# A change to a kernel

A Trainium2 kernel in raw Bass. Each change is traced through the code before it is run; then its result is given, and at the end why.

## The inputs

From the reference program:

~~~python
D_MODEL = 1024
BATCH = 1
SEQ = 256
DEPTH = 2
HEAD_DIM = 64
N_HEADS = D_MODEL // HEAD_DIM
N_HEADS_A = N_HEADS // 2
N_KV_A = N_HEADS_A // 4
N_HEADS_B = N_HEADS - N_HEADS_A
D_FF = 4 * D_MODEL
GRID_W = 64
AXIAL_THETA = 10000.0
ROPE_THETA = 500000.0
ROPE_DIM = HEAD_DIM // 4
BLOCK_Q = 128
DILATED_PATTERNS = ((128, 1), (512, 4), (2048, 16))
NORM_EPS = 1e-6
NEG_INF = -1e30
QA_W = N_HEADS_A * HEAD_DIM
KVA_W = N_KV_A * HEAD_DIM
QB_W = N_HEADS_B * HEAD_DIM
IN_W = QA_W + 2 * KVA_W + 3 * QB_W
MIX_W = QA_W + QB_W
D_A = D_MODEL // 2
HEAD_A = 64
N_HEADS_A_2 = D_A // HEAD_A
LORA_DECAY = 64
LORA_ICLR = 64
LORA_GATE = 128
N_DIR = 2
C_RWKV = 3 * D_A + N_DIR * LORA_DECAY + N_DIR * LORA_ICLR + LORA_GATE
RWKV_SPLITS = [D_A, 2 * D_A, 3 * D_A, 3 * D_A + N_DIR * LORA_DECAY,
               3 * D_A + N_DIR * LORA_DECAY + N_DIR * LORA_ICLR]
DECAY_SCALE = math.exp(-0.5)
GN_EPS = 64e-5
HEAD_B = 64
D_B = D_MODEL // 2
N_HEADS_B_2 = D_B // (2 * HEAD_B)
def setup_inputs(seed=0):
    out = dict(first_inputs(seed))
    for name, value in second_inputs(seed + 1).items():
        if name != "x":
            out[name + "_2"] = value
    return out
def setup_inputs(seed=0):
    import zlib
    import numpy as np
    out = dict(_drawn_inputs(seed))
    spreads = {}
    factors = {'q_norm': 4.014,
     'k_norm': 4.505,
     'out_norm_b': 2.768,
     'norm_ffn1_2': 4.372,
     'ln_x_g_2': 23.565,
     'ln_x_b_2': 21.74,
     'q_gain_2': 8.0,
     'k_gain_2': 8.0,
     'subln_g_2': 15.478,
     'norm_ffn2_2': 5.373}
    for name, (base, spread) in spreads.items():
        noise = np.random.default_rng([zlib.crc32(name.encode()), seed]).standard_normal(out[name].shape)
        drawn = base * np.exp(spread * noise) if base else spread * noise
        out[name] = __import__('jax').numpy.asarray(drawn.astype(out[name].dtype))
    for name, factor in factors.items():
        out[name] = (out[name] * factor).astype(out[name].dtype)
    return out
~~~

## The kernel

This version passes the check below. Parts that the changes do not touch are left out, as marked.

~~~python
from contextlib import ExitStack
import concourse.bass as bass
from concourse import mybir
F32 = mybir.dt.float32
ALU = mybir.AluOpType
ACT = mybir.ActivationFunctionType
AX = mybir.AxisListType
P = 128
S = 256
D = 1024
DT = D // P
NORM_EPS = 1e-6
BANK = 512
SLOT = 4096
class Core:
    def __init__(self, nc, ctx):
        self.nc = nc
        self.psum = ctx.enter_context(nc.psum_tensor("psum", [P, 8, BANK], F32))
        self.slots = [ctx.enter_context(nc.sbuf_tensor(f"weight_slot{s}", [P, SLOT], F32)) for s in range(2)]
        self.xT = ctx.enter_context(nc.sbuf_tensor("xT", [P, DT, S], F32))
        self.hT = ctx.enter_context(nc.sbuf_tensor("hT", [P, DT, S], F32))
        self.scratch = ctx.enter_context(nc.sbuf_tensor("scratch", [P, 2 * DT, S], F32))
        self.sq, self.root = self.scratch[:, 0:DT, :], self.scratch[:, DT:2 * DT, :]
        self.rstd = ctx.enter_context(nc.sbuf_tensor("rstd", [P, S], F32))[:, :]
        self.square_sum = ctx.enter_context(nc.sbuf_tensor("square_sum", [P, S], F32))[:, :]
        self.eps = ctx.enter_context(nc.sbuf_tensor("eps", [P, 4], F32))
        self.used = []
    def sem(self, name):
        s = self.nc.alloc_semaphore(name)
        self.used.append(s)
        return s
# ... lines 32 to 47 left out
def in_pairs(eng, n_chunks, first_slot, chunk, unrolled=0, after=0):
    pairs = n_chunks // 2
    begin, looped = after // 2, max(pairs - unrolled - after // 2, 0)
    def one(c, turn, place):
        chunk(c, turn, (first_slot + place) % 2)
    if looped > 1:
        with eng.Fori(0, looped) as i:
            one(2 * i + 2 * begin, i + begin, 0)
            one(2 * i + 2 * begin + 1, i + begin, 1)
        begin += looped
    for i in range(begin, pairs):
        one(2 * i, i, 0)
        one(2 * i + 1, i, 1)
# ... lines 61 to 67 stand in the diff
        self.landed = [core.sem(f"{name}_landed{s}") for s in range(2)]
# ... lines 69 to 77 stand in the diff
            sp.dma_start(dst, src).then_inc(self.landed[slot], 16)
    def prefetch(self, sp):
# ... lines 80 to 152 stand in the diff
    squared_dve = core.sem(f"{name}_squared_dve")
    summed = core.sem(f"{name}_summed")
    rooted = core.sem(f"{name}_rooted")
    inverted = core.sem(f"{name}_inverted")
    sq, root = core.sq, core.root
    n = len(groups)
    with nc.Block() as block:
        @block.sync
        def _(sp):
            if loads is not None:
                loads(sp)
        @block.gpsimd
        def _(pool):
            if beside is not None:
                beside.pool(pool, 4)
        @block.scalar
        def _(act):
            for g in groups:
                a, b = g[0], g[(len(g) - 1) // 2]
                act.activation(sq[:, a - groups[0][0]:b + 1 - groups[0][0], :], src[:, a:b + 1, :],
                               ACT.Square).then_inc(squared_act, 1)
            if beside is not None:
                beside.act(act, 2)
            for i in range(n):
                act.wait_ge(summed, i + 1)
                act.activation(root[:, i, :], core.psum[:, i, 0:S], ACT.Sqrt, bias=core.eps[:, 0:1],
                               scale=1.0 / width).then_inc(rooted, 1)
            if beside is not None:
                beside.act(act, 2)
        @block.tensor
        def _(pe):
# ... lines 184 to 186 left out
            for i, g in enumerate(groups):
# ... lines 188 to 195 left out
                last.then_inc(summed, 1)
# ... lines 197 to 199 left out
        def _(dve):
            for g in groups:
                if len(g) > 1:
                    a, b = g[(len(g) - 1) // 2 + 1], g[-1]
                    dve.tensor_tensor(sq[:, a - groups[0][0]:b + 1 - groups[0][0], :], src[:, a:b + 1, :],
                                      src[:, a:b + 1, :], ALU.mult).then_inc(squared_dve, 1)
            for i, g in enumerate(groups):
                dve.wait_ge(rooted, i + 1)
                dve.reciprocal(root[:, i, :], root[:, i, :]).then_inc(inverted, 1)
                dve.wait_ge(inverted, i + 1)
                for t in g:
                    dve.scalar_tensor_tensor(dst[:, t, :], src[:, t, :], gains(t), root[:, i, :],
                                             ALU.mult, ALU.mult)
def open_layer(core, name, load_params, gain, first_stream, later=(), at_hand=()):
    nc = core.nc
    landed = core.sem(f"{name}_landed")
    with nc.Block() as block:
        @block.sync
        def _(sp):
            for dst, src in load_params:
                sp.dma_start(dst, src).then_inc(landed, 16)
            first_stream.prefetch(sp)
            for dst, src, sem in later:
                sp.dma_start(dst, src).then_inc(sem, 16)
            sp.wait_ge(landed, 16 * len(load_params))
            for sem, value in at_hand:
                sp.wait_ge(sem, value)
        @block.scalar
        def _(act):
            act.activation(core.sq[:, :, :], core.xT[:], ACT.Square)
        @block.vector
        def _(dve):
            dve.wait_ge(landed, 16 * len(load_params))
            for t in range(DT):
                dve.tensor_scalar(core.hT[:, t, :], core.xT[:, t, :], gain[:, t:t + 1], None, ALU.mult)
def scaled_tiles(core, dst, n_tiles, extra=None):
    def dve_chunk(dve, c, turn, slot, banks, ready, act_done):
        for j in range(n_tiles):
            ready(j)
            last = dve.tensor_tensor(dst[:, bass.ds(c * n_tiles + j, 1), :], banks[j].unsqueeze(1),
                                     core.rstd.unsqueeze(1), ALU.mult)
        if extra is not None:
            extra(dve, c)
        return last
    return dve_chunk
def adding(core, name, n_tiles, scale, gain=None):
    if gain is None:
        def dve_chunk(dve, c, turn, slot, banks, ready, act_done):
            for j in range(n_tiles):
                ready(j)
                at = core.xT[:, bass.ds(c * n_tiles + j, 1), :]
                last = dve.scalar_tensor_tensor(at, banks[j].unsqueeze(1), scale, at, ALU.mult, ALU.add)
            return last
        return {"act_chunk": None, "dve_chunk": dve_chunk}, None
    added = core.sem(f"{name}_added")
    summed = core.sem(f"{name}_squares_summed")
    def opening(dve):
        dve.memset(core.square_sum, 0.0).then_inc(summed, 1)
    def dve_chunk(dve, c, turn, slot, banks, ready, act_done):
        for j in range(n_tiles):
            ready(j)
            at = core.xT[:, bass.ds(c * n_tiles + j, 1), :]
            dve.scalar_tensor_tensor(at, banks[j].unsqueeze(1), scale, at, ALU.mult, ALU.add).then_inc(added, 1)
        for j in range(n_tiles):
            dve.wait_ge(added, c * n_tiles + j + 1)
            last = dve.tensor_scalar(core.hT[:, bass.ds(c * n_tiles + j, 1), :],
                                     core.xT[:, bass.ds(c * n_tiles + j, 1), :],
                                     gain[:, bass.ds(c * n_tiles + j, 1)], None, ALU.mult)
        for j in range(n_tiles):
            dve.wait_ge(act_done, n_tiles * turn + j + 1)
            dve.wait_ge(summed, c * n_tiles + j + 1)
            dve.tensor_tensor(core.square_sum, core.square_sum, core.sq[:, slot * n_tiles + j, :], ALU.add)\
               .then_inc(summed, 1)
        return last
    def act_chunk(act, c, turn, slot, banks, ready, act_done):
        for j in range(n_tiles):
            act.wait_ge(added, c * n_tiles + j + 1)
            act.activation(core.sq[:, slot * n_tiles + j, :].unsqueeze(1),
                           core.xT[:, bass.ds(c * n_tiles + j, 1), :], ACT.Square).then_inc(act_done, 1)
    return {"act_chunk": act_chunk, "dve_chunk": dve_chunk}, opening
def plain_stream(core, name, weight, layer, k_tiles, n_chunks, cols, src, act_chunk=None, dve_chunk=None, **options):
    view = weight.rearrange("l (k p) n -> l p k n", p=P)
    def slot_view(s):
        return core.slots[s][:, 0:k_tiles * cols].rearrange("p (k n) -> p k n", n=cols)
    def load(c, s):
        return [(slot_view(s), view[layer, :, :, bass.ts(c, cols)])]
    def tiles(s):
        return [[(slot_view(s)[:, k, j * P:(j + 1) * P], src[:, k, :]) for k in range(k_tiles)]
                for j in range(cols // P)]
    return Stream(core, name, n_chunks, load, tiles, act_chunk, dve_chunk, **options)
class Background:
    def __init__(self, core, name, first_slot, n_chunks, load, pieces):
        self.core, self.first_slot, self.load, self.pieces, self.n_chunks = core, first_slot, load, pieces, n_chunks
        self.landed = [core.sem(f"{name}_landed{s}") for s in range(2)]
        self.made, self.copied, self.scaled = (core.sem(f"{name}_{x}") for x in ("made", "copied", "scaled"))
        self.n_loads = len(load(0, 0))
        self.at = {"pe": 0, "act": 0, "pool": 0}
    def issue(self, sp, c, slot):
        for dst, src in self.load(c, slot):
            sp.dma_start(dst, src).then_inc(self.landed[slot], 16)
    def release_slot(self, sp, c):
        sp.wait_ge(self.made, max(i for i, piece in enumerate(self.pieces) if piece[0] == c - 2) + 1)
    def reload(self, sp, c):
        self.release_slot(sp, c)
        self.issue(sp, c, (self.first_slot + c) % 2)
    def pe(self, pe, n):
        for i in range(self.at["pe"], self.at["pe"] + n):
            c, products, _ = self.pieces[i]
            slot = (self.first_slot + c) % 2
            if i == 0 or self.pieces[i - 1][0] != c:
                pe.wait_ge(self.landed[slot], 16 * self.n_loads * (c // 2 + 1))
            if i >= 2:
                pe.wait_ge(self.copied, i - 1)
            products = products(slot)
# ... lines 314 to 323 left out
    def pool(self, pool, n):
        for i in range(self.at["pool"], self.at["pool"] + n):
            out = self.pieces[i][2]
            pool.wait_ge(self.copied, i + 1)
            pool.tensor_tensor(out, out, self.core.rstd, ALU.mult).then_inc(self.scaled, 1)
        self.at["pool"] += n
HD = 64
A_TILES = range(0, 5)
VA_TILE = 5
QB_TILE, KB_TILE, VB_TILE = 6, 10, 14
PROJ_TILES = 18
def window_projection(core, w_in, layer, proj, first_slot):
# ... lines 336 to 338 left out
    def load(c, s):
        first = (QB_TILE + 4 * c) * P
        return [(slot_view(s), view[layer, :, :, first:first + 4 * P])]
    def products(j):
# ... lines 343 to 345 left out
def rope_stage(core, proj, values, k_swapped, cst, beside, next_stream):
# ... lines 347 to 355 left out
    tiles = [(t, "A", t < 4) for t in A_TILES] + [(t, "B", t < KB_TILE) for t in range(QB_TILE, VB_TILE)]
# ... lines 357 to 359 left out
        def _(sp):
            for c in range(2):
                beside.release_slot(sp, 3 + c)
                next_stream.issue(sp, c, (next_stream.first_slot + c) % 2)
# ... lines 364 to 396 left out
        def _(act):
            def store(i):
                act.wait_ge(turned, i + 1)
                act.activation(values[:, :, i * P:(i + 1) * P],
                               core.psum[:, 4 + i % 2, 0:S].rearrange("p (k c) -> p k c", k=2),
                               ACT.Copy).then_inc(stored, 1)
            beside.act(act, 6)
            store(0)
            act.wait_ge(keys_swapped, 1)
            act.activation(k_swapped[:, :], core.psum[:, 5, 0:S], ACT.Copy).then_inc(keys_copied, 1)
            beside.act(act, 2)
            for i in range(1, len(v_tiles)):
                store(i)
# ... lines 410 to 425 left out
        def _(dve):
            for i, (t, kind, is_q) in enumerate(tiles):
                sin = cst[f"sin{kind}{'q' if is_q else 'k'}"]
                dve.wait_ge(swapped, i + 1)
                if i >= 2:
                    dve.wait_ge(rotated, i - 1)
                dve.tensor_tensor(core.root[:, i % 2, :], core.psum[:, i % 4, 0:S], sin, ALU.mult)\
                   .then_inc(by_sin, 1)
                dve.wait_ge(by_sin, i + 1)
                dve.wait_ge(by_cos, i + 1)
                dve.tensor_tensor(proj[:, t, :], proj[:, t, :], core.root[:, i % 2, :], ALU.add)\
                   .then_inc(rotated, 1)
def attention_stage(core, proj, values, k_swapped, yT, cst, work):
# ... lines 439 to 444 left out
    inverted = core.sem("att_inverted")
# ... lines 446 to 467 left out
    def before(h):
        return sum(is_biased(i) for i in range(h + 1))
    with nc.Block() as block:
# ... lines 471 to 529 left out
        def _(dve):
# ... lines 531 to 534 left out
            def peak(h):
# ... lines 536 to 539 left out
                if is_biased(h):
                    dve.tensor_tensor(biased_s[:, h % DEEP, :, :], scores, cst["window"], ALU.add)\
                       .then_inc(biased, 1)
                    dve.wait_ge(biased, before(h))
                    scores = biased_s[:, h % DEEP, :, :]
                dve.tensor_reduce(negmax[:, h % DEEP, :], scores, AX.X, ALU.max, negate=True).then_inc(maxed, 1)
            def normalize(h):
                dve.wait_ge(exped, 2 * (h + 1))
                dve.reciprocal(sums[:, h % DEEP, :], sums[:, h % DEEP, :]).then_inc(inverted, 1)
                dve.wait_ge(inverted, h + 1)
# ... lines 550 to 560 left out
class Pack:
    def __init__(self):
        self.at, self.width = {}, 0
# ... lines 564 to 581 left out
def first_block(core, layers, w):
    nc = core.nc
    ctx = ExitStack()
    with ctx:
        def sb(name, shape):
            return ctx.enter_context(nc.sbuf_tensor(name, shape, F32))
# ... lines 588 to 594 left out
        core.ones = cst["ones"]
        proj = sb("proj", [P, PROJ_TILES, S])
        yT = sb("yT", [P, DT, S])
        uT = sb("uT", [P, 32, S])
# ... lines 599 to 609 left out
            def _(sp):
                sp.dma_start(core.xT[:], w["x"]).then_inc(x_landed, 16)
                sp.dma_start(consts[:], w["first_consts"]).then_inc(start_loads, 16)
                sp.dma_start(final[:], w["final_norm"]).then_inc(start_loads, 16)
                sp.wait_ge(x_landed, 16)
            @block.vector
            def _(dve):
                dve.memset(core.eps[:, 0:1], NORM_EPS)
                dve.memset(core.eps[:, 1:2], GN_EPS)
        share = core.second_consts.shape[1] // layers
        assert share * layers == core.second_consts.shape[1]
        with nc.Fori(0, layers) as layer:
            def relu_scaled(dve, c, turn, slot, banks, ready, act_done):
                for j in range(4):
                    ready(j)
                    if j == 0:
                        dve.wait_ge(squared[slot], turn + 1)
                    last = dve.scalar_tensor_tensor(relu[:, slot, j, :], banks[j], 0.0, core.rstd, ALU.max, ALU.mult)
# ... lines 628 to 630 left out
            def squares(act, c, turn, slot, banks, ready, act_done):
                for j in range(4):
                    if j < 3:
                        act.wait_ge(scaled[slot], 3 * turn + j + 1)
                    else:
                        act.wait_ge(up.evacuated[slot], turn + 2)
                    last = act.activation(uT[:, bass.ds(c * 4 + j, 1), :], relu[:, slot, j, :].unsqueeze(1),
                                          ACT.Square)
                last.then_inc(squared[slot], 1)
            scaled = [core.sem(f"up_scaled{s}") for s in range(2)]
            squared = [core.sem(f"up_squared{s}") for s in range(2)]
            def up_opening(dve):
                for s in range(2):
                    dve.sem_inc(squared[s], 1)
            out_adds, out_opening = adding(core, "out", 2, 1.0, par["norm2"])
            down_adds, _ = adding(core, "down", 1, 1.0)
            project = plain_stream(core, "proj", w["w_in"][:, :, 0:QB_TILE * P], layer, DT, 2, 384, core.hT,
                                   dve_chunk=scaled_tiles(core, proj, 3))
# ... lines 649 to 655 stand in the diff
                         core.second_landed)], [(start_loads, 32)])
            project.run(then=window_project, squares=[core.sq[:, t, :] for t in range(DT)])
            norm_stage(core, "qk_norm", proj, proj,
                       lambda t: par["q_norm" if t < 4 else "k_norm"][:, 0:1],
                       [[t] for t in A_TILES], cst["head_ones"], HD, lambda sp: window_project.reload(sp, 2),
                       window_project)
            rope_stage(core, proj, values, k_swapped, cst, window_project, out)
# ... lines 663 to 671 stand in the diff
        core.close_layer()
        core.release()
F2 = 2816
F2T = F2 // P
G_DIRS = 2
R_TILE, K_TILE, V_TILE, DW_TILE, DA_TILE, DG_TILE = 0, 4, 8, 12, 13, 14
DQ_TILE, DK_TILE, DV_TILE = 15, 19, 23
# ... lines 679 to 684 left out
def second_params():
    p = Pack()
    for name, n in (("norm_ffn1", DT), ("norm_mix", DT), ("norm_ffn2", DT), ("mu", 15), ("w0", 8), ("a0", 8),
# ... lines 688 to 691 left out
def second_consts():
    p = Pack()
    for name, n in (("ident", P), ("ones", P), ("head_ones", P), ("alibi", 4 * 2 * S), ("keep", 2 * 2 * P),
# ... lines 695 to 697 left out
def swiglu_streams(core, name, w_gate_up, w_down, layer, uT, work, gain=None):
    view = w_gate_up.rearrange("l (k p) (b n) -> l p k b n", p=P, b=2)
    gated = core.sem(name + "_gated")
    scaled = core.sem(name + "_scaled")
    def slot_view(s):
        return core.slots[s][:].rearrange("p (k b n) -> p k b n", k=DT, b=2)
    def load(c, s):
        return [(slot_view(s)[:, :, b, :], view[layer, :, :, b, bass.ts(c, 256)]) for b in range(2)]
    def tiles(s):
        return [[(slot_view(s)[:, k, b, j * P:(j + 1) * P], core.hT[:, k, :]) for k in range(DT)]
                for j in range(2) for b in range(2)]
    def act_chunk(act, c, turn, slot, banks, ready, act_done):
        for j in range(2):
            act.wait_ge(scaled, 2 * c + j + 1)
            act.activation(work[:, slot, 2 + j, :], work[:, slot, j, :], ACT.Sigmoid).then_inc(act_done, 1)
    def dve_chunk(dve, c, turn, slot, banks, ready, act_done):
        gate, sigmoid = work[:, slot, 0:2, :], work[:, slot, 2:4, :]
        up = core.sq[:, 2 * slot:2 * slot + 2, :]
        for j in range(2):
            ready(2 * j)
            dve.tensor_tensor(gate[:, j, :], banks[2 * j], core.rstd, ALU.mult).then_inc(scaled, 1)
            ready(2 * j + 1)
            last = dve.tensor_tensor(up[:, j, :], banks[2 * j + 1], core.rstd, ALU.mult)
            if j == 0:
                last.then_inc(gated, 1)
            dve.wait_ge(act_done, 2 * turn + j + 1)
            dve.tensor_tensor(gate[:, j, :], gate[:, j, :], sigmoid[:, j, :], ALU.mult).then_inc(gated, 1)
            dve.wait_ge(gated, 3 * c + 2 + j)
            dve.tensor_tensor(uT[:, bass.ds(c * 2 + j, 1), :], gate[:, j, :].unsqueeze(1),
# ... lines 727 to 733 stand in the diff
    HEADS = 4
    QK_NORM, TURN_V, LAMBDA, HEAD, OUT_NORM = 0, 11, 15, 18, 38
    BEATS = OUT_NORM + 7
    def __init__(self, core, pT, oT, cst, par, b):
        self.core, self.pT, self.oT, self.cst, self.par, self.b = core, pT, oT, cst, par, b
        self.squared = core.sem("diff_squared")
        self.summed = core.sem("diff_summed")
        self.rooted = core.sem("diff_rooted")
        self.inverted = core.sem("diff_inverted")
# ... lines 743 to 772 left out
    def pe(self, pe, k):
        core, b = self.core, self.b
        item = self.norm_item(k, 1)
        if item:
            n, _, _, matrix, _ = item
            pe.wait_ge(self.squared, n + 1)
            if n >= 2:
                pe.wait_ge(self.rooted, n - 1)
            pe.matmul(core.psum[:, 6 + n % 2, 0:S], matrix, core.square_sum, start=True, stop=True)\
              .then_inc(self.summed, 1)
        j = k - self.TURN_V
        if 0 <= j < self.HEADS:
            pe.wait_ge(self.rooted, 8)
# ... lines 786 to 823 left out
    def act(self, act, k):
        core, b = self.core, self.b
        item = self.norm_item(k, 0)
        if item:
            n, src, _, _, _ = item
            if n >= 1:
                act.wait_ge(self.summed, n)
            if n >= 8:
                act.wait_ge(self.stored, 2 * self.HEADS)
            act.activation(core.square_sum, src, ACT.Square).then_inc(self.squared, 1)
        item = self.norm_item(k, 2)
        if item:
            n, _, _, _, width = item
            act.wait_ge(self.summed, n + 1)
            if n >= 2:
                act.wait_ge(self.normed, n - 1)
            act.activation(b["root"][:, n % 2, :], core.psum[:, 6 + n % 2, 0:S], ACT.Sqrt, bias=core.eps[:, 0:1],
                           scale=1.0 / width).then_inc(self.rooted, 1)
# ... lines 842 to 851 left out
        if part == 1:
            for m in range(2):
                act.wait_ge(self.maxed, 2 * j + m + 1)
                for qt in range(2):
                    act.activation(b["probs"][:, m, qt, :], b["probs"][:, m, qt, :], ACT.Exp,
                                   bias=b["negmax"][:, m, qt:qt + 1],
# ... lines 858 to 867 left out
    def dve(self, dve, k):
        core, b, par, lam = self.core, self.b, self.par, self.b["lam"]
        item = self.norm_item(k, 3)
        if item:
            n, src, gain, _, _ = item
            root = b["root"][:, n % 2, :]
            dve.wait_ge(self.rooted, n + 1)
            dve.reciprocal(root, root).then_inc(self.inverted, 1)
            dve.wait_ge(self.inverted, n + 1)
# ... lines 877 to 900 left out
        if part == 2:
# ... lines 902 to 904 left out
            dve.reciprocal(sums[:, :, :], sums[:, :, :]).then_inc(self.sums_ready, 1)
# ... lines 906 to 916 left out
def token_mixer(core, pT, mixed, mu):
    step = core.sem("shift_steps")
    n_steps = [0]
    def mix(dve, part):
        a, b = 5 * part, 5 * part + 5
        def then(ins):
# ... lines 923 to 935 left out
def diff_projection(core, w_in, layer, pT, first_slot):
# ... lines 937 to 939 left out
    def load(c, s):
        first = (DQ_TILE + 4 * c) * P
        return [(slot_view(s), view[layer, :, :, first:first + 4 * P])]
    def products(j):
# ... lines 944 to 946 left out
def scan_inputs_stage(core, pT, b, cst, par, mix, beside):
# ... lines 948 to 963 left out
    with nc.Block() as block:
# ... lines 965 to 992 left out
        def _(sp):
            beside.reload(sp, 2)
        @block.gpsimd
        def _(pool):
            beside.pool(pool, 4)
            pool.wait_ge(scanned, 1)
            pool.tensor_tensor(b["decay"][:, :, :, :], b["sum"][:, :, :, :], b["decay"][:, :, :, :], ALU.subtract)
            beside.pool(pool, 4)
        @block.scalar
        def _(act):
# ... lines 1003 to 1005 left out
            for i, (kind, g, n) in enumerate(items):
                beside.act(act, pieces_at.get(i, 0))
                if i == 16:
                    act.wait_ge(mixed, 2)
                    for n_k in range(4):
                        key, gain = pT[:, K_TILE + n_k, :], par["k_k"][:, n_k:n_k + 1]
                        act.activation(core.sq[:, n_k, :], key, ACT.Square, scale=gain).then_inc(keyed, 1)
                        act.activation(b["kk"][:, n_k, :], key, ACT.Copy, scale=gain).then_inc(keyed, 1)
# ... lines 1014 to 1017 left out
                else:
                    dst, bias = (b["decay"], par["w0"]) if kind == "decay" else (b["rate"], par["a0"])
# ... lines 1020 to 1068 left out
def scan_operands_stage(core, pT, b, cst, beside):
# ... lines 1070 to 1086 left out
    BANKS = 6
    with nc.Block() as block:
        @block.gpsimd
        def _(pool):
            for g in range(2):
                pool.wait_ge(exped, 3 * g + 3)
                pool.tensor_tensor(b["key"][:, g], b["key"][:, g], b["sum"][:, g], ALU.mult).then_inc(keys_fed, 1)
            beside.pool(pool, 4)
# ... lines 1095 to 1150 left out
def chunk_stage(core, b, cst, bufs, diff):
# ... lines 1152 to 1187 left out
    with nc.Block() as block:
        @block.tensor
        def _(pe):
# ... lines 1191 to 1197 left out
            for rnd, (tt, j) in enumerate(rounds):
                for at, name in enumerate(steps):
                    for g in range(2):
# ... lines 1201 to 1221 left out
                        elif name == "turn":
                            for q in range(4):
                                product(b["key"], tt, j, g, q, 3 * g + q % 2)
                            pe.wait_ge(dve_took, count(by_dve, "products", rnd, g))
# ... lines 1226 to 1314 left out
        def _(dve):
            n_steps = [0]
            def then(ins):
# ... lines 1318 to 1356 left out
def state_stage(core, b, cst, par, oT, gates, next_stream):
# ... lines 1358 to 1365 left out
    rooted = core.sem("outputs_rooted")
# ... lines 1367 to 1373 left out
    with nc.Block() as block:
        @block.sync
        def _(sp):
            for c in range(2):
                gates.issue(sp, c, (gates.first_slot + c) % 2)
            for c in range(2, gates.n_chunks):
                gates.reload(sp, c)
            for c in range(2):
                gates.release_slot(sp, gates.n_chunks + c)
                next_stream.issue(sp, c, (next_stream.first_slot + c) % 2)
        @block.gpsimd
        def _(pool):
            gates.pool(pool, N_GATES)
        @block.tensor
        def _(pe):
# ... lines 1389 to 1409 left out
            for turn, (src, first, sem) in enumerate(((y, 2, mean_made), (y2, 4, var_made))):
# ... lines 1411 to 1418 left out
        def _(act):
            gates.act(act, 3)
            act.wait_ge(var_made, 1)
            act.activation(rt, bank4(4), ACT.Sqrt, bias=core.eps[:, 1:2], scale=1.0 / HD).then_inc(rooted, 1)
            gates.act(act, 4)
            for i in range(0, N_GATES, 4):
# ... lines 1425 to 1429 left out
                tiles = b["gates"][i // DT][:, i % DT:i % DT + 4, :]
                act.activation(tiles, tiles, ACT.Sigmoid)
        @block.vector
        def _(dve):
            n_steps = [0]
            def then(ins):
# ... lines 1436 to 1456 left out
            dve.wait_ge(rooted, 1)
# ... lines 1458 to 1464 left out
            dve.tensor_tensor(oT, yc, b["gate"][:, :, :], ALU.mult)
N_GATES = 2 * DT
def gate_products(core, w_in, layer, gates):
# ... lines 1468 to 1470 left out
    def load(c, s):
        first = (PT + 4 * c) * P
        return [(slot_view(s), view[layer, :, :, first:first + 4 * P])]
    def products(j):
        return lambda s: [(slot_view(s)[:, k, j * P:(j + 1) * P], core.hT[:, k, :]) for k in range(DT)]
    return Background(core, "gates", 0, N_GATES // 4, load,
                      [(i // 4, products(i % 4), gates[i // DT][:, i % DT, :]) for i in range(N_GATES)])
def merge_stream(core, layer, w, oaT, obT, gates, mergedT, tmp):
# ... lines 1479 to 1481 left out
    def load(c, s):
        return [(slot_view(s)[:, x], branch[layer, :, x, :, bass.ts(c, 2 * P)]) for x in range(2)]
    def tiles(s):
        return [[(slot_view(s)[:, x, k, j * P:(j + 1) * P], (oaT, obT)[x][:, k, :]) for k in range(4)]
                for j in range(2) for x in range(2)]
    gated = core.sem("merge_gated")
    def dve_chunk(dve, c, turn, slot, banks, ready, act_done):
        for j in range(2):
            for x in range(2):
                ready(2 * j + x)
                dve.tensor_tensor(tmp[:, slot, 2 * j + x, :].unsqueeze(1), banks[2 * j + x].unsqueeze(1),
                                  gates[x][:, bass.ds(c * 2 + j, 1), :], ALU.mult).then_inc(gated, 1)
        for j in range(2):
            dve.wait_ge(gated, 4 * c + 2 * j + 2)
# ... lines 1496 to 1502 stand in the diff
    with ctx:
        def sb(name, shape):
            return ctx.enter_context(nc.sbuf_tensor(name, shape, F32))
        cpack, ppack = second_consts(), second_params()
        consts = core.second_consts
        params = sb("second_parameters", [P, ppack.width])
        lam_work = sb("lam_work", [P, 8])
        cst = {n: cpack.of(consts, n) for n in cpack.at}
        par = {n: ppack.of(params, n) for n in ppack.at}
        core.ones = cst["ones"]
# ... lines 1513 to 1516 left out
        b = {"decay": eight(hidden[:, 0:8, :]), "sum": eight(hidden[:, 8:16, :]), "incl": eight(hidden[:, 16:24, :]),
             "rate": sb("rate", [P, 2, 4, S]), "key": sb("key", [P, 2, 4, S]), "ar": sb("ar", [P, 2, 2, 4, S]),
             "kk": sb("kk", [P, 4, S]), "bonus": sb("bonus", [P, 4, S]), "gate": sb("gate", [P, 4, S])}
# ... lines 1520 to 1557 left out
            def _(sp):
                sp.wait_ge(core.second_landed, 16 * layers)
        with nc.Fori(0, layers) as layer:
            params_landed, lams_landed = core.sem("second_params_rest_landed"), core.sem("lambda_init_landed")
# ... lines 1562 to 1565 left out
            ffn1_up, ffn1_down, ffn1_opening = swiglu_streams(
                core, "ffn1", w["ffn1_in_2"], w["ffn1_out_2"], layer, hidden, work, par["norm_mix"])
            project = plain_stream(core, "proj2", w["w_in_2"][:, :, 0:DQ_TILE * P], layer, DT, 5, 384, core.hT,
                                   dve_chunk=scaled_tiles(core, pT, 3, mix_between),
                                   first_slot=ffn1_down.next_slot, unrolled=2)
            diff_project = diff_projection(core, w["w_in_2"], layer, pT, project.next_slot)
            gates = gate_products(core, w["w_in_2"], layer, b["gates"])
            merge = merge_stream(core, layer, w, oaT, obT, b["gates"], mergedT, work)
            out_adds, out_opening = adding(core, "out2", 2, 1.0, par["norm_ffn2"])
            out = plain_stream(core, "out2", w["w_out_2"], layer, DT, 4, 256, mergedT, **out_adds)
            ffn2_up, ffn2_down, _ = swiglu_streams(
                core, "ffn2", w["ffn2_in_2"], w["ffn2_out_2"], layer, hidden, work)
            open_layer(core, "second_params",
# ... lines 1579 to 1595 stand in the diff
    import numpy as np
    a = np.asarray(a)
    return np.ascontiguousarray(a.reshape(a.shape[:-1] + (-1, P)).swapaxes(-1, -2))
def _first_constants():
    import numpy as np
    pack = first_consts()
    out = np.zeros((P, pack.width), np.float32)
    put = lambda name, a: out.__setitem__((slice(None), slice(*np.cumsum(pack.at[name]))), a)
    p = np.arange(P)
    put("ident", np.eye(P))
    put("ones", 1.0)
# ... lines 1607 to 1620 left out
    for q, scale in (("q", HD ** -0.5), ("k", 1.0)):
# ... lines 1622 to 1627 left out
    bias = np.where(count > 0, np.log(np.maximum(count, 1)), -1e30)
    put("window", bias.reshape(2, P, S).transpose(1, 0, 2).reshape(P, 2 * S))
    return out
def _second_constants():
# ... lines 1632 to 1641 left out
    bias = -slopes[:, None, None] * np.abs(t[:, None] - t[None, :]).astype(np.float32)
# ... lines 1643 to 1684 left out
def build_program(nc, w, out):
    layers = w["w_in"].shape[0]
    with ExitStack() as ctx:
        core = Core(nc, ctx)
        core.second_consts = ctx.enter_context(nc.sbuf_tensor("second_constants", [P, second_consts().width], F32))
        core.second_landed = nc.alloc_semaphore("second_constants_landed")
        first_block(core, layers, w)
        second_block(core, layers, w)
        written = nc.alloc_semaphore("output_written")
        with nc.Block() as block:
            @block.sync
            def _(sp):
                sp.dma_start(out, core.xT[:]).then_inc(written, 16)
                sp.wait_ge(written, 16)
# ... lines 1699 to 1710 left out
~~~

## The check

Each version is built for the chip and then run in the instruction-level simulator with its race detector on. The run must end, and the outputs must be finite and agree with the reference within bounds. A version can fail by a data race, a semaphore race, a deadlock, NaN or inf, wrong values, a read of memory that it has not written, or a refusal by the build. The simulator fills memory that was never written with NaN and refuses most reads of bytes that still belong to an earlier tile. The race detector takes semaphore waits and drains, with what follows from them, as order. Queue order serves between TensorE's matmuls and transposes, except in the row-tile case below; on another engine it does not order a compute instruction's write after an earlier compute instruction's read, whatever the distance. It also counts as data races, when nothing orders them, two engines on one PSUM bank and 32-partition quadrant, reads included; two matmuls from different row tiles of one tiling mode into one bank and quadrant; and two Pool instructions in which different Q7 cores both read or both write the same 16 partitions, the cores being counted from each operand's start partition. A wait on an engine's compute instruction covers its earlier compute instructions. Most reads of SBUF or PSUM bytes last written under another tensor's name are refused, padding included.

## Change 1, to the kernel above

~~~diff
--- before.py
+++ after.py
@@ -61,7 +61,8 @@
     if n_chunks % 2:
         one(n_chunks - 1, pairs, 0)
 class Stream:
-    def __init__(self, core, name, n_chunks, load, tiles, act_chunk, dve_chunk, first_slot=0, unrolled=0):
+    def __init__(self, core, name, n_chunks, load, tiles, act_chunk, dve_chunk, first_slot=0, unrolled=0,
+                 results=None, written=None):
         self.core, self.n_chunks, self.load, self.tiles = core, n_chunks, load, tiles
         self.act_chunk, self.dve_chunk = act_chunk, dve_chunk
         self.first_slot, self.unrolled = first_slot, unrolled
@@ -69,9 +70,10 @@
         self.ready = [core.sem(f"{name}_ready{s}") for s in range(2)]
         self.act_done = [core.sem(f"{name}_act_done{s}") for s in range(2)]
         self.evacuated = [core.sem(f"{name}_evacuated{s}") for s in range(2)]
-        self.name = name
         self.n_tiles = len(tiles(0))
         self.n_loads = len(load(0, 0))
+        self.name = name
+        self.results, self.written = results or self.n_tiles, written
         self.next_slot = (first_slot + n_chunks) % 2
     def issue(self, sp, c, slot):
         for dst, src in self.load(c, slot):
@@ -80,73 +82,110 @@
         for c in range(2):
             self.issue(sp, c, (self.first_slot + c) % 2)
     def banks(self, slot):
-        return [self.core.psum[:, slot * self.n_tiles + j, 0:S] for j in range(self.n_tiles)]
+        return [self.core.psum[:, slot * 4 + j, 0:S] for j in range(self.n_tiles)]
+    def uses(self, slot):
+        return (self.n_chunks + (slot == self.first_slot)) // 2
+    def wait_written(self, eng, slot):
+        eng.wait_ge(self.evacuated[slot], self.uses(slot) + 1)
+        if self.written is not None:
+            eng.wait_ge(self.written[slot], self.uses(slot) + 1)
     def run(self, then=None, squares=None, opening=None, arrived=None):
+        run_streams(self.core, [(self, dict(squares=squares, opening=opening, arrived=arrived))], then)
+    def sync_part(self, sp, then, arrived):
+        def chunk(c, turn, slot):
+            sp.wait_ge(self.ready[slot], self.n_tiles * (turn + 1))
+            self.issue(sp, c, slot)
+        in_pairs(sp, self.n_chunks, self.first_slot, chunk, self.unrolled, after=2)
+        if then is not None:
+            for c in range(2):
+                slot = (then.first_slot + c) % 2
+                sp.wait_ge(self.ready[slot], self.n_tiles * (self.uses(slot) + 1))
+                then.issue(sp, c, slot)
+        if arrived is not None:
+            sp.wait_ge(arrived, 16)
+    def tensor_part(self, pe, before, squares):
         core, n_tiles = self.core, self.n_tiles
-        landed, ready, act_done, evacuated = self.landed, self.ready, self.act_done, self.evacuated
-        second_slot = 1 - self.first_slot
+        for s in range(2):
+            pe.sem_inc(self.ready[s], n_tiles)
+        def sum_squares():
+            for k, sq in enumerate(squares):
+                last = pe.matmul(self.sum_bank, core.ones, sq, start=(k == 0), stop=(k == len(squares) - 1))
+            last.then_inc(self.summed, 1)
+        def chunk(c, turn, slot, late=None):
+            pe.wait_ge(self.landed[slot], 16 * self.n_loads * (turn + 1))
+            pe.wait_ge(self.evacuated[slot], turn + 1)
+            for j, (bank, products) in enumerate(zip(self.banks(slot), self.tiles(slot))):
+                for k, (lhsT, rhs) in enumerate(products):
+                    if late is not None and j == 0 and k == len(products) - late:
+                        before.wait_written(pe, 1 - slot)
+                        if squares is not None:
+                            sum_squares()
+                    last = pe.matmul(bank, lhsT, rhs, start=(k == 0), stop=(k == len(products) - 1))
+                last.then_inc(self.ready[slot], 1)
+        if before is None:
+            if squares is not None:
+                sum_squares()
+            in_pairs(pe, self.n_chunks, self.first_slot, chunk, self.unrolled)
+        else:
+            before.wait_written(pe, self.first_slot)
+            pe.sem_inc(self.evacuated[self.first_slot], 1)
+            chunk(0, 0, self.first_slot, late=before.results)
+            chunk(1, 0, 1 - self.first_slot)
+            in_pairs(pe, self.n_chunks, self.first_slot, chunk, self.unrolled, after=2)
+    def scalar_part(self, act, squares):
+        core = self.core
         if squares is not None:
-            summed, rooted, inverted = (core.sem(f"{self.name}_{x}") for x in ("summed", "rooted", "inverted"))
-        sum_bank = core.psum[:, 7 if second_slot else n_tiles - 1, 0:S]
-        shape = (self.n_chunks, self.first_slot)
-        def uses(slot):
-            return (self.n_chunks + (slot == self.first_slot)) // 2
-        with core.nc.Block() as block:
-            @block.sync
-            def _(sp):
-                def chunk(c, turn, slot):
-                    sp.wait_ge(ready[slot], n_tiles * (turn + 1))
-                    self.issue(sp, c, slot)
-                in_pairs(sp, *shape, chunk, self.unrolled, after=2)
-                if then is not None:
-                    for c in range(2):
-                        slot = (then.first_slot + c) % 2
-                        sp.wait_ge(ready[slot], n_tiles * (uses(slot) + 1))
-                        then.issue(sp, c, slot)
-                if arrived is not None:
-                    sp.wait_ge(arrived, 16)
-            @block.tensor
-            def _(pe):
-                for s in range(2):
-                    pe.sem_inc(ready[s], n_tiles)
-                if squares is not None:
-                    for k, sq in enumerate(squares):
-                        last = pe.matmul(sum_bank, core.ones, sq, start=(k == 0), stop=(k == len(squares) - 1))
-                    last.then_inc(summed, 1)
-                def chunk(c, turn, slot):
-                    pe.wait_ge(landed[slot], 16 * self.n_loads * (turn + 1))
-                    pe.wait_ge(evacuated[slot], turn + 1)
-                    for bank, products in zip(self.banks(slot), self.tiles(slot)):
-                        for k, (lhsT, rhs) in enumerate(products):
-                            last = pe.matmul(bank, lhsT, rhs, start=(k == 0), stop=(k == len(products) - 1))
-                        last.then_inc(ready[slot], 1)
-                in_pairs(pe, *shape, chunk, self.unrolled)
-            @block.scalar
-            def _(act):
-                if squares is not None:
-                    act.wait_ge(summed, 1)
-                    act.activation(core.rstd, sum_bank, ACT.Sqrt, bias=core.eps[:, 0:1], scale=1.0 / D)\
-                       .then_inc(rooted, 1)
-                def chunk(c, turn, slot):
-                    self.act_chunk(act, c, turn, slot, self.banks(slot),
-                                   lambda j: act.wait_ge(ready[slot], n_tiles * (turn + 1) + j + 1), act_done[slot])
-                if self.act_chunk is not None:
-                    in_pairs(act, *shape, chunk, self.unrolled)
-            @block.vector
-            def _(dve):
-                dve.sem_inc(evacuated[self.first_slot], 1)
-                if opening is not None:
-                    opening(dve)
-                if squares is not None:
-                    dve.wait_ge(rooted, 1)
-                    dve.reciprocal(core.rstd, core.rstd).then_inc(inverted, 1)
-                    dve.wait_ge(inverted, 1)
-                dve.sem_inc(evacuated[second_slot], 1)
-                def chunk(c, turn, slot):
-                    self.dve_chunk(dve, c, turn, slot, self.banks(slot),
-                                   lambda j: dve.wait_ge(ready[slot], n_tiles * (turn + 1) + j + 1),
-                                   act_done[slot]).then_inc(evacuated[slot], 1)
-                in_pairs(dve, *shape, chunk, self.unrolled)
+            act.wait_ge(self.summed, 1)
+            act.activation(core.rstd, self.sum_bank, ACT.Sqrt, bias=core.eps[:, 0:1], scale=1.0 / D)\
+               .then_inc(self.rooted, 1)
+        def chunk(c, turn, slot):
+            self.act_chunk(act, c, turn, slot, self.banks(slot),
+                           lambda j: act.wait_ge(self.ready[slot], self.n_tiles * (turn + 1) + j + 1),
+                           self.act_done[slot])
+        if self.act_chunk is not None:
+            in_pairs(act, self.n_chunks, self.first_slot, chunk, self.unrolled)
+    def vector_part(self, dve, before, squares, opening):
+        core = self.core
+        if before is None:
+            dve.sem_inc(self.evacuated[self.first_slot], 1)
+        if opening is not None:
+            opening(dve)
+        if squares is not None:
+            dve.wait_ge(self.rooted, 1)
+            dve.reciprocal(core.rstd, core.rstd).then_inc(self.inverted, 1)
+            dve.wait_ge(self.inverted, 1)
+        dve.sem_inc(self.evacuated[1 - self.first_slot], 1)
+        def chunk(c, turn, slot):
+            self.dve_chunk(dve, c, turn, slot, self.banks(slot),
+                           lambda j: dve.wait_ge(self.ready[slot], self.n_tiles * (turn + 1) + j + 1),
+                           self.act_done[slot]).then_inc(self.evacuated[slot], 1)
+        in_pairs(dve, self.n_chunks, self.first_slot, chunk, self.unrolled)
+def run_streams(core, chain, then=None):
+    streams = [stream for stream, _ in chain]
+    options = [dict(squares=None, opening=None, arrived=None) | given for _, given in chain]
+    before = [None] + streams[:-1]
+    for stream, o in zip(streams, options):
+        stream.sum_bank = core.psum[:, 4 * (1 - stream.first_slot) + 3, 0:S]
+        if o["squares"] is not None:
+            stream.summed, stream.rooted, stream.inverted = (
+                core.sem(f"{stream.name}_{x}") for x in ("summed", "rooted", "inverted"))
+    with core.nc.Block() as block:
+        @block.sync
+        def _(sp):
+            for stream, after, o in zip(streams, streams[1:] + [then], options):
+                stream.sync_part(sp, after, o["arrived"])
+        @block.tensor
+        def _(pe):
+            for stream, older, o in zip(streams, before, options):
+                stream.tensor_part(pe, older, o["squares"])
+        @block.scalar
+        def _(act):
+            for stream, o in zip(streams, options):
+                stream.scalar_part(act, o["squares"])
+        @block.vector
+        def _(dve):
+            for stream, older, o in zip(streams, before, options):
+                stream.vector_part(dve, older, o["squares"], o["opening"])
 def norm_stage(core, name, src, dst, gains, groups, summing, width, loads=None, beside=None):
     nc = core.nc
     squared_act = core.sem(f"{name}_squared_act")
@@ -649,7 +688,7 @@
             window_project = window_projection(core, w["w_in"], layer, proj, project.next_slot)
             out = plain_stream(core, "out", w["w_out"], layer, DT, 4, 256, yT, first_slot=1, **out_adds)
             up = plain_stream(core, "up", w["w_mlp_in"], layer, DT, 8, 512, core.hT, squares, relu_scaled,
-                              first_slot=1)
+                              first_slot=1, written=squared)
             down = plain_stream(core, "down", w["w_mlp_out"], layer, 32, 8, P, uT, first_slot=1, **down_adds)
             open_layer(core, "first_params", [(params[:], w["first_params"][layer])], par["norm1"], project,
                        [(core.second_consts[:, bass.ts(layer, share)], w["second_consts"][:, bass.ts(layer, share)],
@@ -663,9 +702,9 @@
             attention_stage(core, proj, values, k_swapped, yT, cst, work)
             norm_stage(core, "out_norm", yT, yT, lambda t: par["out_norm"][:, t:t + 1],
                        [range(0, 4), range(4, 8)], cst["ones"], D // 2)
-            out.run(then=up, opening=out_opening)
-            up.run(then=down, squares=[core.square_sum], opening=up_opening)
-            down.run()
+            run_streams(core, [(out, dict(opening=out_opening)),
+                               (up, dict(squares=[core.square_sum], opening=up_opening)),
+                               (down, {})])
             core.close_layer()
         norm_stage(core, "final_norm", core.xT, core.xT, lambda t: final[:, t:t + 1], [range(DT)],
                    cst["ones"], D)
@@ -727,7 +766,7 @@
                               up[:, j, :].unsqueeze(1), ALU.mult)
         return last
     adds, opening = adding(core, name + "_down", 1, 0.5, gain)
-    up = Stream(core, name + "_up", F2 // 256, load, tiles, act_chunk, dve_chunk)
+    up = Stream(core, name + "_up", F2 // 256, load, tiles, act_chunk, dve_chunk, results=2)
     down = plain_stream(core, name + "_down", w_down, layer, F2T, 8, P, uT, first_slot=up.next_slot, **adds)
     return up, down, opening
 class DiffAttention:
@@ -1496,7 +1535,7 @@
             last = dve.tensor_tensor(mergedT[:, bass.ds(c * 2 + j, 1), :], tmp[:, slot, 2 * j, :].unsqueeze(1),
                                      tmp[:, slot, 2 * j + 1, :].unsqueeze(1), ALU.add)
         return last
-    return Stream(core, "merge", DT // 2, load, tiles, None, dve_chunk)
+    return Stream(core, "merge", DT // 2, load, tiles, None, dve_chunk, results=2)
 def second_block(core, layers, w):
     nc = core.nc
     ctx = ExitStack()
@@ -1579,17 +1618,16 @@
                        [(params[:, 0:DT], w["second_params"][layer][:, 0:DT])], par["norm_ffn1"], ffn1_up,
                        [(params[:, DT:], w["second_params"][layer][:, DT:], params_landed),
                         (lams[:], w["lam_consts"][layer], lams_landed)])
-            ffn1_up.run(then=ffn1_down, arrived=params_landed, squares=[core.sq[:, t, :] for t in range(DT)])
-            ffn1_down.run(then=project, arrived=lams_landed, opening=ffn1_opening)
-            project.run(then=diff_project, squares=[core.square_sum])
+            run_streams(core, [
+                (ffn1_up, dict(arrived=params_landed, squares=[core.sq[:, t, :] for t in range(DT)])),
+                (ffn1_down, dict(arrived=lams_landed, opening=ffn1_opening)),
+                (project, dict(squares=[core.square_sum]))], then=diff_project)
             scan_inputs_stage(core, pT, b, cst, par, mix, diff_project)
             scan_operands_stage(core, pT, b, cst, diff_project)
             chunk_stage(core, b, cst, bufs, DiffAttention(core, pT, obT, cst, par, att))
             state_stage(core, b, cst, par, oaT[:, :, :], gates, merge)
-            merge.run(then=out)
-            out.run(then=ffn2_up, opening=out_opening)
-            ffn2_up.run(then=ffn2_down, squares=[core.square_sum])
-            ffn2_down.run()
+            run_streams(core, [(merge, {}), (out, dict(opening=out_opening)),
+                               (ffn2_up, dict(squares=[core.square_sum])), (ffn2_down, {})])
             core.close_layer()
         core.release()
 def _feature_tiles(a):
~~~

### Trace

1. The hunks in order.
 - `Stream.__init__` gains `results` and `written`; `self.results = results or self.n_tiles`.
 - `banks(slot)` becomes `psum[:, slot * 4 + j]`. `uses` and `wait_written` are new.
 - `run` delegates to `run_streams`. Its four engine bodies become `sync_part`, `tensor_part`, `scalar_part` and `vector_part`, inside one Block per chain.
 - `tensor_part` gains `late`, the first chunks peeled, and a PE `sem_inc` of `evacuated[first_slot]`.
 - `up` gets `written=squared`; gate/up and merge streams get `results=2`.
 - Chains: (out, up, down), (ffn1_up, ffn1_down, project), (merge, out, ffn2_up, ffn2_down).

2. Banks. n_tiles: proj 3, out 2, up 4, down 1, gate/up 4, merge 4. The new banks are 0..3 for slot 0 and 4..7 for slot 1. The sum bank is `4 * (1 - first_slot) + 3`: bank 7 for first_slot 0, bank 3 for first_slot 1. For `up` (first_slot 1) bank 3 is also slot 0's tile 3, and slot 0 is held by `evacuated[0]`, raised after `inverted`. That covers the Sqrt read.

3. Sync. `out` has n_chunks 4, first_slot 1. `in_pairs` with after=2 gives chunk 2 in slot 1 at turn 1, waiting `ready[1] >= 2*2`, that is 2 initial plus chunk 0's two. Then `then`: for up c=0, slot 1, `uses(1)` = 2, wait 2*3=6, so chunks 0 and 2 are done. The weight slot is free. up then issues its own from c=2, waiting on `up.ready[1] >= 8`. Chain order on SP is the same as across the Blocks. `ffn1_up` has 11 chunks: `uses(0)` = 6, `uses(1)` = 5; next_slot 1, so ffn1_down starts at slot 1 with 8 chunks. ffn1_up's tail at slot 1 is chunk 9 and at slot 0 is chunk 10. ffn1_down c=0 goes to slot 1 after chunk 9.

4. SP waits with `arrived`: `sp.wait_ge(arrived, 16)` used to hold the Block's end, so that the engines of the next Block saw `params_landed`. `ffn1_up` has `arrived=params_landed`, and `ffn1_down` uses `par["norm_mix"]`, which is in `params[:, DT:]`, in its DVE chunk as `gain[...]`. Previously the ffn1_up Block's end ordered this DMA before ffn1_down's reads. Now only SP waits, inside the same Block. Does another wait on DVE order it? ffn1_down's DVE chunk waits `ready(j)` on `ready[slot]`, raised by PE after `pe.wait_ge(self.landed[slot], 16)`. landed[slot] is raised by ffn1_down's DMAs, issued by SP.

5. When are those issued? `sync_part` for ffn1_up issues `then` chunks 0 and 1 first, then `sp.wait_ge(arrived, 16)`. So chunks 0 and 1 of ffn1_down are issued before the wait on params. Chunk 2 is issued after it, so its products follow it. Chunk 0's DVE read of `gain[:, ds(0,1)]` in `dve.tensor_scalar(core.hT...)` follows `ready` and `added`, whose chain goes through DMAs issued before the arrival wait. Does another DMA order the params load? Later DMAs were issued by SP after the params DMA, but the Trainium skill's DMA page says completion is not FIFO per issuing engine. `open_layer` waits only on `landed` and on `at_hand`, which is empty for the second block.

6. Could DVE or ACT wait on `params_landed` elsewhere before? The printed `adding` waits are `ready`, `added`, `act_done` and `summed`; `opening` is a memset. `swiglu_streams` passes the gain straight in. PE's waits are `landed`, `evacuated`, and `wait_written`. None names `params_landed`. Is there a path through SP's later actions? SP after the arrival wait runs ffn1_down's `sync_part`: chunk 2 waits `ready[1] >= 1*2`, met once chunk 0's matmuls finish. DVE's chunk 0 needs none of chunk 2. So the read of `norm_mix` column 0 in chunk 0, and column 1 in chunk 1, follows no wait on `params_landed`. From chunk 2 on, the DMA issued after the arrival wait orders them.

7. Would the detector see it? The write is a DMA to `params[:, DT:]`. `Pack` order is norm_ffn1, norm_mix, norm_ffn2, so `norm_mix` is columns 8..15 of `params`, inside `[DT:]`. The DMA's completion is signalled on `params_landed`. Is there some indirect wait after an observed completion? ffn1_up's chunk 2 onward is issued by SP before the arrival wait, and SP is the only waiter. Lines 1562 to 1565 are left out, but they come before `open_layer`, where the load is issued, so a wait issued directly there could not cover this layer's load. The physical time would be long past, yet for this DMA write and DVE read the check takes only waits and drains, with what follows from them, as order.

8. `lams_landed`: waited by SP after ffn1_down's issue of project. The readers of `lams` are in later stages after the Block; `mix_between` mixes pT with `mu` from `params`. `mu` is read in project, after SP's arrival wait and chunk 2 of ffn1_down, and so is ordered. This one closes.

9. PE hand-over. For ffn1_down after ffn1_up: `before.wait_written(pe, 1)` waits `evacuated[1] >= 5+1`. The initial inc plus 5 chunks makes 6, reachable. For slot 0: 6+1 = 7. `late=before.results`=2 splits at product k = 22-2 = 20, and the last older chunk (10) writes uT tiles 20 and 21, so the earlier 20 products read tiles 0..19 from chunks 0..9. Chunk 9 is covered by `evacuated[1]`, chunk 8 by the same DVE queue. For up after out: products 6, 7 late, and chunk 3 writes hT tiles 6, 7. For down after up: late=4 with `written[0] >= 4+1`; `squared` gets 1 from `up_opening` and 4 chunks, reaching 5.

10. Do rstd and the squares cross? `up` with squares: `sum_squares` runs in mid-chunk, after `wait_written(1 - slot)`. `square_sum`'s last add comes before the next chunk increment? `dve_chunk` in `adding` returns `last`, the tensor_scalar, but `.then_inc(evacuated)` is chained onto that returned instruction, issued before the `square_sum` adds. So `evacuated` fires before the final add into `core.square_sum`. In the old code the Block's end covered this.

11. Test with out → up: DVE chunk 3 issues adds, the hT tensor_scalars (the last carries `added`-ordered evacuated), then waits `act_done` and adds to `square_sum` with `summed` (the adding semaphore). PE's `before.wait_written(pe, 0)` waits `evacuated[0] >= 3`, met at the tensor_scalar. PE then runs `core.ones x core.square_sum` without waiting for `out_squares_summed`. This is an unordered pair: a DVE write and a PE read of `square_sum`, with PE possibly reading a sum that lacks tiles 6 and 7.

12. Does `written` close it? out has `written=None`, so only evacuated is waited. PE has up to 6 products of about 256 columns before the wait, which is then met by `evacuated`; the adds follow after ACT's Square. PE reads early on practically every schedule. This occurs in the first block, layer 0, before step 6's place in the second block.

13. Weighing. Step 11 is met first: PE's read of `square_sum` in the `out` → `up` chain races with DVE's last adds. The semaphores otherwise add up, so no hang precedes it. Wrong values would follow, but the detector names the unordered accesses first. Step 6 adds a doubt about `params`. The forecast is a data race.

Verdict before the run: it fails with a data race (chance of passing: 4 in 100).

### Result

The version failed with a data race.

~~~text
RaceCondition: Single-core race (core 0)
READ(square_sum) without proper synchronization with prior op WRITE(square_sum) which is DVE instruction #169, but this READ is only synchronized with DVE instructions through #168.
Prior Instruction I-1971 : DVE TensorTensor wait:S[out_squares_summed]>=R[DVE_tmp_1938] out=[dt.float32@square_sum_set:[[256, 128], [1, 256]]] in=[dt.float32@square_sum_set:[[256, 128], [1, 256]], dt.float32@scratch_set:[[4096, 128], [1, 256]]] op=AluOpType.add  update:S[out_squares_summed]++1
Current Instruction I-1401 :  PE Matmult wait:S[out_evacuated0]>=3 out=[dt.float32@psum_set+1536:[[4096, 128], [1, 256]]] in=[dt.float32@square_sum_set:[[256, 128], [1, 256]], dt.float32@first_constants_set+128:[[3328, 128], [1, 128]]] start_tensor_calc=True stop_tensor_calc=True tile_size=(128, 128) tile_position=(0, 0)  update:S[up_summed]++1
~~~

## Trying a fix

Steps 10 and 11: `out_evacuated0>=3` covers DVE through #168, not add #169. PE needs `out_squares_summed>=9` first. Step 6's params need a DVE wait if nothing else orders them. Likewise `swiglu_streams` signals evacuation before its last `uT` product, exposing tiles 19 and 21; that product must carry the signal.

~~~diff
--- before.py
+++ after.py
@@ -63,5 +63,5 @@
 class Stream:
     def __init__(self, core, name, n_chunks, load, tiles, act_chunk, dve_chunk, first_slot=0, unrolled=0,
-                 results=None, written=None):
+                 results=None, written=None, sums=None):
         self.core, self.n_chunks, self.load, self.tiles = core, n_chunks, load, tiles
         self.act_chunk, self.dve_chunk = act_chunk, dve_chunk
@@ -74,5 +74,5 @@
         self.n_loads = len(load(0, 0))
         self.name = name
-        self.results, self.written = results or self.n_tiles, written
+        self.results, self.written, self.sums = results or self.n_tiles, written, sums
         self.next_slot = (first_slot + n_chunks) % 2
     def issue(self, sp, c, slot):
@@ -120,4 +120,5 @@
                         before.wait_written(pe, 1 - slot)
                         if squares is not None:
+                            pe.wait_ge(before.sums, DT + 1)
                             sum_squares()
                     last = pe.matmul(bank, lhsT, rhs, start=(k == 0), stop=(k == len(products) - 1))
@@ -187,4 +188,6 @@
             for stream, older, o in zip(streams, before, options):
                 stream.vector_part(dve, older, o["squares"], o["opening"])
+                if o["arrived"] is not None:
+                    dve.wait_ge(o["arrived"], 16)
 def norm_stage(core, name, src, dst, gains, groups, summing, width, loads=None, beside=None):
     nc = core.nc
@@ -316,5 +319,5 @@
             act.activation(core.sq[:, slot * n_tiles + j, :].unsqueeze(1),
                            core.xT[:, bass.ds(c * n_tiles + j, 1), :], ACT.Square).then_inc(act_done, 1)
-    return {"act_chunk": act_chunk, "dve_chunk": dve_chunk}, opening
+    return {"act_chunk": act_chunk, "dve_chunk": dve_chunk, "sums": summed}, opening
 def plain_stream(core, name, weight, layer, k_tiles, n_chunks, cols, src, act_chunk=None, dve_chunk=None, **options):
     view = weight.rearrange("l (k p) n -> l p k n", p=P)
@@ -763,5 +766,5 @@
             dve.tensor_tensor(gate[:, j, :], gate[:, j, :], sigmoid[:, j, :], ALU.mult).then_inc(gated, 1)
             dve.wait_ge(gated, 3 * c + 2 + j)
-            dve.tensor_tensor(uT[:, bass.ds(c * 2 + j, 1), :], gate[:, j, :].unsqueeze(1),
+            last = dve.tensor_tensor(uT[:, bass.ds(c * 2 + j, 1), :], gate[:, j, :].unsqueeze(1),
                               up[:, j, :].unsqueeze(1), ALU.mult)
         return last
~~~

The memset and eight adds bring the sum semaphore to 9 in all three hand-overs, and none of them needs a later PE product, so no deadlock follows. DVE sees the parameters before `norm_mix`, and evacuation now covers both `uT` tiles of a chunk. The remaining risk is an alias or wait in left-out lines, such as those of `work`, `mergedT` and `relu`, that relied on a Block's end. The printed chains look closed, so a pass is likelier. Chance of passing: 82 in 100.

The patched version passed the check.

The pass confirms that the patched version meets the check; it was not run on a chip. The wait for 9 cures the reported race. The `uT` and `arrived` hunks were not run alone, so "Step 6's params need a DVE wait" is not proven, and the DVE wait on `lams_landed` is likely more order than needed. The price is that gate/up banks are released only after the final `uT` product. All three chains stay merged.

## Why change 1 failed

A wait on an engine's compute instruction covers that instruction and the earlier compute instructions of its engine, not later ones; the check and the message both say so. Before the change, `out` and `up` ran in separate Blocks, and the Block's end protected the read of `square_sum`.

A chip could be harmed too: the Trainium skill's overview calls engines independent and synchronised only by semaphores. The pending adds also wait for ScalarE squares, so PE can take a partial sum and give a wrong `rstd`.

The trace in hindsight. The forecast of a data race was right, and steps 10 and 11 decided it.

Step 9 is false in "Chunk 9 is covered by `evacuated[1]`". There `last` was the scaled up product, issued before chunk 9's final `uT` write, tile 19. That tile is read at k = 19, before the late wait at k = 20. The patched version moves `last` to the `uT` write; no run shows this race.

Steps 6 and 7 suspected a `params` race. No printed wait on `params_landed` orders chunk 0's gain read, but no run reported the pair, and the patched version adds a DVE wait there.

To carry over. When stages separated by Block ends are merged into one Block, check for each buffer that the next stage reads or overwrites whether its waits order it after the last conflicting access of the stage before. A signal from the engine that makes that access serves if it is raised by that access or by a later compute instruction, and not if it is raised by an earlier instruction of the same chunk.
